# A change to a kernel

A Trainium2 kernel in raw Bass. Each change is traced through the code before it is run; then its result is given, and at the end why.

## The inputs

From the reference program:

~~~python
D_MODEL = 1024
BATCH = 1
SEQ = 256
DEPTH = 2
GRID_W = 64
CTX_LEN = 256
HEADS_A = 4
HD_A = 64
VD_A = 2 * HD_A
WIDTH_A = HEADS_A * VD_A
HEADS_B = 4
KV_HEADS_B = 2
REP_B = HEADS_B // KV_HEADS_B
HD_B = 64
WIDTH_B = HEADS_B * HD_B
WINDOW = 128
BLOCK = 128
CONV_CH = 256
CONV_K = 31
MIX_WIDTH = WIDTH_A + WIDTH_B + CONV_CH
SEG_QA = HEADS_A * 2 * HD_A
SEG_KA = HEADS_A * 2 * HD_A
SEG_VA = HEADS_A * VD_A
SEG_QB = HEADS_B * HD_B
SEG_KB = KV_HEADS_B * HD_B
SEG_VB = KV_HEADS_B * HD_B
SEG_UC = 2 * CONV_CH
IN_WIDTH = SEG_QA + SEG_KA + SEG_VA + SEG_QB + SEG_KB + SEG_VB + SEG_UC
SPLIT_POINTS = (SEG_QA,
                SEG_QA + SEG_KA,
                SEG_QA + SEG_KA + SEG_VA,
                SEG_QA + SEG_KA + SEG_VA + SEG_QB,
                SEG_QA + SEG_KA + SEG_VA + SEG_QB + SEG_KB,
                SEG_QA + SEG_KA + SEG_VA + SEG_QB + SEG_KB + SEG_VB)
N_EXPERTS = 16
N_GROUPS = 4
EXPERTS_PER_GROUP = N_EXPERTS // N_GROUPS
TOP_K = 2
def setup_inputs(seed: int = 0) -> dict:
    key = jax.random.key(seed)
    ks = jax.random.split(key, 24)
    D = D_MODEL
    def nrm(k, shape, s):
        return jax.random.normal(k, shape, jnp.float32) * s
    return {
        'x': nrm(ks[0], (BATCH, SEQ, D), 1.0),
        'c': nrm(ks[1], (BATCH, D), 1.0),
        'ctx': nrm(ks[2], (BATCH, CTX_LEN, D), 1.0),
        'c_ctx': nrm(ks[3], (D,), 1.0),
        'w_ada': nrm(ks[4], (DEPTH, D, 6 * D), 0.5 * D ** -0.5),
        'b_ada': nrm(ks[5], (DEPTH, 6 * D), 0.02),
        'g_mix': 1.0 + nrm(ks[6], (DEPTH, D), 0.05),
        'w_in': nrm(ks[7], (DEPTH, D, IN_WIDTH), D ** -0.5),
        'diff_lambda': nrm(ks[8], (DEPTH, 4, HD_A), 0.1),
        'diff_norm_g': 1.0 + nrm(ks[9], (DEPTH, VD_A), 0.05),
        'attn_sink': nrm(ks[10], (DEPTH, HEADS_B), 0.5),
        'conv_w': nrm(ks[11], (DEPTH, CONV_K, CONV_CH), CONV_K ** -0.5),
        'conv_b': nrm(ks[12], (DEPTH, CONV_CH), 0.02),
        'conv_ln_g': 1.0 + nrm(ks[13], (DEPTH, CONV_CH), 0.05),
        'conv_ln_b': nrm(ks[14], (DEPTH, CONV_CH), 0.02),
        'w_out': nrm(ks[15], (DEPTH, MIX_WIDTH, D), MIX_WIDTH ** -0.5),
        'g_ffn': 1.0 + nrm(ks[16], (DEPTH, D), 0.05),
        'router_w': nrm(ks[17], (D, N_EXPERTS), D ** -0.5),
        'router_bias': nrm(ks[18], (N_EXPERTS,), 0.01),
        'w1': nrm(ks[19], (DEPTH, N_EXPERTS, D, EXPERT_FF), D ** -0.5),
        'w3': nrm(ks[20], (DEPTH, N_EXPERTS, D, EXPERT_FF), D ** -0.5),
        'w2': nrm(ks[21], (DEPTH, N_EXPERTS, EXPERT_FF, D), EXPERT_FF ** -0.5),
        'g_final': 1.0 + nrm(ks[22], (D,), 0.05),
    }
def setup_inputs(seed=0):
    import zlib
    import numpy as np
    out = dict(_drawn_inputs(seed))
    spreads = {}
    factors = {'diff_lambda': 2.881,
     'attn_sink': 25.563,
     'conv_b': 6.345,
     'conv_ln_g': 3.389,
     'conv_ln_b': 8.0,
     'diff_norm_g': 3.422}
    for name, (base, spread) in spreads.items():
        noise = np.random.default_rng([zlib.crc32(name.encode()), seed]).standard_normal(out[name].shape)
        drawn = base * np.exp(spread * noise) if base else spread * noise
        out[name] = jnp.asarray(drawn.astype(out[name].dtype))
    for name, factor in factors.items():
        out[name] = (out[name] * factor).astype(out[name].dtype)
    return out
~~~

## The kernel

This version passes the check below. Parts that the changes do not touch are left out, as marked.

~~~python
import itertools
import math
from contextlib import ExitStack
import concourse.bass as bass
import numpy as np
from concourse import mybir
P = 128
D = 1024
KD = D // P
S_LAT = 256
S_CTX = 256
TOK = S_LAT + S_CTX
TILES = TOK // P
DEPTH = 2
GRID_W = 64
HD = 64
BLK_A, BLK_B = 4, 2
BLK = BLK_A + BLK_B
VW = 512 + 128
CH = 256
# ... lines 21 to 34 stand in the diff
WINDOW = 128
CHUNK = 512
QUADS = 6 * D // CHUNK // 4
OUT_N = D // CHUNK
RING = 6
GROUPS = 3
EXTRA = 3 * GROUPS - RING
C_ID, C_TRI, C_ONE = 0, 128, 256
C_ROPE = 384
C_MASK = C_ROPE + 2 * 128
C_I16 = C_MASK + 2 * 256
C_I4 = C_I16 + 16
C_TOK = C_I4 + 4
C_SLOT = C_TOK + TILES
C_COL = C_SLOT + P
C_LT = C_COL + CB
C_Q = C_LT + E_N * E_N
C_W = C_Q + 1
def routed(l):
    return TOK if l < DEPTH - 1 else S_LAT
def lambda_init(l):
    return 0.8 - 0.6 * math.exp(-0.3 * l)
def constants():
# ... lines 58 to 76 left out
    c[:, C_SLOT:C_SLOT + P] = r % SLOT
    c[:, C_COL:C_COL + CB] = np.arange(CB)
    e = np.arange(E_N)
    c[:, C_LT:C_LT + E_N * E_N] = (e[None, :] < e[:, None]).reshape(-1)
    c[:, C_Q] = NG * NO_ROW + r // SLOT
# ... lines 82 to 138 left out
def ring_plan():
    uses, at, front, experts = [0] * (RING + EXTRA), 0, [], []
    for l in range(DEPTH):
# ... lines 142 to 149 left out
        for e in range(E_N):
# ... lines 151 to 160 left out
    last = {j[0]: j for j in in_jobs(l)}
# ... lines 162 to 173 left out
def t_jobs(l):
    return [(n, m) for n, (_, u) in enumerate(units_of(l)) for m in range(1 if u < BLK_A else 2)]
def attention_steps(l):
    units, tj = units_of(l), t_jobs(l)
    out = [("S", 0), ("S", 1)]
    for n in range(len(units)):
        if n + 2 < len(units):
            out.append(("S", n + 2))
        out += [("T", k) for k, (a, _) in enumerate(tj) if a == n]
        out += [("O", k) for k, (a, _) in enumerate(tj) if a == n - 1]
        if units[n][1] == 2 and units[n][0] > 0:
            out.append(("M", units[n][0] - 1))
    out += [("O", k) for k, (a, _) in enumerate(tj) if a == len(units) - 1]
    out.append(("M", units[-1][0]))
    return out
def hybrid_moe_kernel(nc, A):
    fp32, i32 = mybir.dt.float32, mybir.dt.int32
# ... lines 191 to 193 left out
    with ctx:
        def sb(name, shape, dt=fp32):
            return ctx.enter_context(nc.sbuf_tensor(name, shape, dt))
        def sem(name):
            return ctx.enter_context(nc.semaphore(name))
        def sems(name, n):
            return [sem(f"{name}_{k}") for k in range(n)]
# ... lines 201 to 209 left out
        rw = sb("rw", [P, KD, E_N])
        rb = sb("rb", [P, E_N])
# ... lines 212 to 229 left out
        area = sb("area", [P, AW])
        at = [0]
        def cut(width, start=None):
            if start is not None:
                at[0] = start
            piece = area[:, at[0]:at[0] + width]
            at[0] += width
            assert at[0] <= AW, at[0]
            return piece
# ... lines 239 to 241 left out
        G = cut(2 * TOK).rearrange("p (c t) -> p c t", c=2)
# ... lines 243 to 263 left out
        H2 = cut(TILES * D).rearrange("p (t d) -> p t d", t=TILES)
        BC[1] = cut(2 * D).rearrange("p (v d) -> p v d", v=2)
        HTR_AT = at[0]
        hTr = cut(KD * P).rearrange("p (k t) -> p k t", k=KD)
        tmp = cut(2 * CHUNK).rearrange("p (b k) -> p b k", b=2)
        R_AT = at[0]
        RW = TILES * E_N
        e_s, e_b, e_v, e_t, e_eq = (cut(RW).rearrange("p (t e) -> p t e", e=E_N) for _ in range(5))
        OH = cut(2 * RW).rearrange("p (k t e) -> p k t e", k=2, e=E_N)
        oh = [OH[:, k] for k in range(2)]
        e_2 = cut(2 * RW).rearrange("p (k t e) -> p k t e", k=2, e=E_N)
        MM = cut(RW).rearrange("p (t e) -> p t e", e=E_N)
        PM = cut((TILES + 1) * E_N).rearrange("p (t e) -> p t e", e=E_N)
        hl = cut(4 * 16).rearrange("p (a g) -> p a g", a=4)
        grp, geq, gcd, gone, gneg = (cut(16).rearrange("p (t g) -> p t g", g=E_G) for _ in range(5))
        gm, cm, vm, cmk0, cmk1, w0, w1k, wsum = (cut(TILES) for _ in range(8))
        rkf = cut(2 * TILES).rearrange("p (k t) -> p k t", k=2)
        rki = cut(2 * TILES).bitcast(i32).rearrange("p (k t) -> p k t", k=2)
        ji = cut(2 * TILES).bitcast(i32).rearrange("p (k t) -> p k t", k=2)
        pi = cut(2 * TILES).bitcast(i32).rearrange("p (k t) -> p k t", k=2)
        PAY = cut(2 * TILES * 2).rearrange("p (k t w) -> p k t w", k=2, w=2)
# ... lines 285 to 303 stand in the diff
        RH = cut(2 * TILES * 2 * CB).rearrange("p (a w c) -> p a w c", w=2, c=CB)
        assert at[0] <= EX_AT
        UNIT = KD * CHUNK
        U7_AT = HTR_AT - UNIT
        piece_step = HTR_AT - EX_AT
        assert EX_AT + UNIT // 2 <= U7_AT and HTR_AT + UNIT // 2 <= R_AT and EX_AT + 2 * piece_step <= AW
        Y = cut(2 * TILES * D, 0).rearrange("p (t k d) -> p t k d", t=TILES, k=2)
        GFIN = cut(D)
        SQ = cut(TILES * D).rearrange("p (t d) -> p t d", t=TILES)
        ps = ctx.enter_context(nc.psum_tensor("ps", [P, 8, CHUNK], fp32))
        B_XT, B_GT, B_W13, B_W2 = 0, 1, 2, 3
        modD = nc.dram_tensor("mod_rows", [DEPTH, 2, 6 * D], fp32).ap()
        h2D = [nc.dram_tensor(f"h2_rows_{l}", [routed(l), D], fp32).ap() for l in range(DEPTH)]
        yD = [nc.dram_tensor(f"expert_rows_{l}", [2 * routed(l), D], fp32).ap() for l in range(DEPTH)]
        full = sems("bank_full", 8)
        evict = sems("bank_evicted", 8)
        ring_full = sems("ring_full", RING + EXTRA)
        ring_free = sems("ring_free", RING + EXTRA)
        cst_in = sem("constants_in")
        par_in = sem("parameters_in")
        x_in = sem("x_in")
# ... lines 325 to 330 left out
        bias_in = sems("bias_in", 2)
        mod_sb = sem("mod_rows_made")
        mod_out = {(l, q): sem(f"mod_rows_stored_{l}_{q}") for l in range(DEPTH) for q in (1, 2)}
# ... lines 334 to 341 left out
        ln_sq = sem("ln_squares")
        ln_v = sem("ln_variance")
        ln_r = sem("ln_rstd")
        ln_n = sem("ln_normed")
        ln_e = sem("ln_exp")
        nm_done = sems("negmax", DEPTH)
        ex_done = sems("exps_b", DEPTH)
        pr_done = sems("probs", DEPTH)
        o_ss = sems("head_squares", DEPTH)
        o_rs = sems("head_rstd", DEPTH)
        o_done = sems("heads_normed", DEPTH)
        gate_in = sems("gate_in", DEPTH)
        gate2_in = sem("ffn_gate_in")
        bc_in = sems("ffn_rows_in", DEPTH)
        bc_done = sems("ffn_scale_made", DEPTH)
        x_add = sems("residual_added", DEPTH)
        ss2 = sems("squares2", DEPTH)
        rs2 = sems("rstd2", DEPTH)
        h2_done = sems("h2_made", DEPTH)
        h2_out = sems("h2_stored", DEPTH)
        m_done = sem("choices_made")
# ... lines 363 to 369 stand in the diff
        gt_rdy = sems("gT_copied", DEPTH)
        w13_full = sems("w13_product", DEPTH)
        si_rdy = sems("silu_made", DEPTH)
# ... lines 373 to 379 stand in the diff
        pool_chain = sem("pool_chain")
        gidx_set = sems("gather_rows_set", DEPTH)
        sidx_set = sems("scatter_rows_set", DEPTH)
        sp_passed = sem("sp_waits_passed")
        pe_passed = sem("pe_waits_passed")
        pool_passed = sem("pool_waits_passed")
        fin_g = sem("final_gain_in")
        fin_o = sem("final_made")
        stored = sem("output_stored")
        def bank(key):
            return ps[:, PLAN[key][0], :]
        def claim(pe, key):
            b, u = PLAN[key]
            if u:
                pe.wait_ge(evict[b], u)
        def made(ins, key):
            ins.then_inc(full[PLAN[key][0]], 1)
        def wait_made(e, key):
            b, u = PLAN[key]
            e.wait_ge(full[b], u + 1)
        def taken(ins, key):
# ... lines 401 to 407 left out
        def hold(e, semaphore, value, passed):
            e.wait_ge(semaphore, value)
            e.sem_inc(passed, 1)
        def bar(l, k):
            return 5 * l + k
        ident = cst[:, C_ID:C_ID + P]
# ... lines 414 to 418 left out
        IN_COL = {"qa": 0, "ka": 1, "va": 2, "b": 3, "uc": 4}
# ... lines 420 to 423 left out
        def w2_of_slot(x):
            if pieces(x) == 2:
                halves = area[:, EX_AT:EX_AT + 2 * piece_step].rearrange("p (a n) -> p a n", a=2)[:, :, 0:UNIT // 2]
            else:
                halves = unit_of_slot(x).rearrange("p (a k) n -> p a (k n)", a=2)
            return halves.rearrange("p a (k n) -> p a k n", k=2)
        def slot(l, n):
            return FRONT[l][n][0]
        def use(l, n):
            return FRONT[l][n][1]
        def arrived(e, l, n):
            e.wait_ge(ring_full[slot(l, n)], 16 * (use(l, n) + 1))
        def expert_slots(l, e):
            return EXPERTS[l][0][e % GROUPS]
        def expert_uses(l, e, x, turn=0):
            return EXPERTS[l][1][x] + e // GROUPS + turn
        def pieces(x):
            return 2 if x == RING + EXTRA - 1 else 1
        def landed(l, e, x, turn=0):
            return 16 * pieces(x) * (expert_uses(l, e, x, turn) + 1)
        w_ada_v = A["w_ada"].rearrange("l (k p) n -> l p k n", p=P)
# ... lines 445 to 451 stand in the diff
            def load(l, n, src):
                if use(l, n):
                    sp.wait_ge(ring_free[slot(l, n)], use(l, n))
                if n == ("ada", 0, 2):
                    sp.wait_ge(par_in, 16 * N_PAR)
                sp.dma_start(ring[:, slot(l, n)], src).then_inc(ring_full[slot(l, n)], 16)
            sp.dma_start(X[:, 0:2], A["x"].rearrange("b (t p) d -> p (b t) d", p=P)).then_inc(x_in, 16)
            sp.dma_start(X[:, 2:4], A["ctx"].rearrange("b (t p) d -> p (b t) d", p=P)).then_inc(x_in, 16)
            for l in range(DEPTH):
                for name in front_units(l):
                    if name[0] == "ada":
                        src = w_ada_v[name[1], :, :, name[2] * CHUNK:(name[2] + 1) * CHUNK]
                    elif name[0] == "out":
                        src = w_out_v[l, :, :, name[1] * CHUNK:(name[1] + 1) * CHUNK]
                    else:
                        src = w_in_v[l, :, :, IN_COL[name[0]] * CHUNK:(IN_COL[name[0]] + 1) * CHUNK]
                    load(l, name, src)
                def load_expert(e, turn, at_e):
                    for w, x in enumerate(expert_slots(l, e)):
                        if isinstance(turn, int) and e == 2 and w == 0:
                            sp.wait_ge(x_add[l], routed(l) // P)
# ... lines 473 to 490 stand in the diff
                for e in range(GROUPS + 1):
                    load_expert(e, 0, e)
                with sp.Fori(1, (E_N - 1) // GROUPS) as i:
                    for q in range(GROUPS):
                        load_expert(1 + q, i, 3 * i + 1 + q)
                for cnd in range(routed(l) // S_LAT):
                    sp.dma_start(gate[:, cnd], modD[l, cnd:cnd + 1, 5 * D:6 * D].broadcast_to([P, D])).then_inc(gate2_in, 16)
                if l < DEPTH - 1:
                    sp.wait_ge(y_in[1], 32 * (l + 1))
        @block.gpsimd
        def _(pool):
            g = nc.gpsimd
            chain = [0]
            def link(ins):
                chain[0] += 1
                ins.then_inc(pool_chain, 1)
                pool.wait_ge(pool_chain, chain[0])
            g.memset(half[:], -0.5)
            g.memset(SC[:], 0.0)
            pool.drain().then_inc(setup, 1)
            def rsqrt(out, s_, m_, n):
# ... lines 512 to 516 left out
            def load_bias(n):
                l_, q = MODS[n]
                for j in range(4):
                    col = (4 * q + j) * CHUNK
                    pool.dma_start(bias_of(n)[32 * j:32 * j + 32, :],
                                   A["b_ada"][l_:l_ + 1, col:col + CHUNK].broadcast_to([32, CHUNK])).then_inc(bias_in[n % 2], 16)
# ... lines 523 to 527 left out
            for l in range(DEPTH):
# ... lines 529 to 547 left out
                            load_bias(n + 2)
                pass_barrier(bar(l, 2))
                if l == 0:
                    for m in mod_out.values():
                        pool.wait_ge(m, 64)
                for cnd in range(conds):
                    pool.dma_start(gate[:, cnd], modD[l, cnd:cnd + 1, 2 * D:3 * D].broadcast_to([P, D])).then_inc(gate_in[l], 16)
                for i in range(nq):
                    pool.wait_ge(o_ss[l], i + 1)
                    rsqrt(rs4[:, i % 2], ss4[:, i % 2], ms4[:, i % 2], 2 * HD).then_inc(o_rs[l], 1)
                barrier(pool, bar(l, 3))
                link(g.memset(xg[:], 0.0))
                for cnd in range(conds):
                    for v in range(2):
                        pool.dma_start(BC[cnd][:, v], modD[l, cnd:cnd + 1, (3 + v) * D:(4 + v) * D].broadcast_to([P, D])).then_inc(bc_in[l], 16)
                pool.dma_start(GF, A["g_ffn"][l:l + 1, :].broadcast_to([P, D])).then_inc(bc_in[l], 16)
                for i in range(nq):
                    pool.wait_ge(ss2[l], i + 1)
                    rsqrt(rstd[:, i:i + 1], ss[:, i:i + 1], ms[:, i:i + 1], D).then_inc(rs2[l], 1)
                pass_barrier(bar(l, 4))
                pool.wait_ge(pl_done, l + 1)
# ... lines 569 to 599 stand in the diff
                for i in range(nq):
                    pool.wait_ge(ss_done, TILES * (l + 1) + i + 1)
                    rsqrt(rstd[:, i:i + 1], ss[:, i:i + 1], ms[:, i:i + 1], D).then_inc(rs_done, 1)
                if l == DEPTH - 1:
                    barrier(pool, bar(l, 6))
        @block.scalar
        def _(act):
            s = nc.scalar
            act.dma_start(CR[0:8, :], A["c"].rearrange("b (r n) -> (b r) n", n=P)).then_inc(c_in, 16)
            act.dma_start(CR[8:16, :], A["c_ctx"].rearrange("(r n) -> r n", n=P)).then_inc(c_in, 16)
            act.dma_start(cst[:], A["cst"]).then_inc(cst_in, 16)
            def par(dst, src):
                act.dma_start(dst, src).then_inc(par_in, 16)
            for l in range(DEPTH):
                r0 = 15 * l
                for at_, name, rows in ((0, "g_mix", 8), (8, "diff_norm_g", 1), (9, "conv_b", 2), (11, "conv_ln_g", 2), (13, "conv_ln_b", 2)):
                    par(PR[r0 + at_:r0 + at_ + rows, :], A[name][l].rearrange("(r n) -> r n", n=P))
            par(CWR[0:DEPTH * KCONV, :], A["conv_w"].rearrange("l k c -> (l k) c"))
            par(DL.rearrange("p l a d -> p (l a d)"),
                A["diff_lambda"].rearrange("l a d -> (l a d)").rearrange("(o n) -> o n", o=1).broadcast_to([P, DEPTH * 4 * HD]))
            par(rw[:], A["router_w"].rearrange("(p k) e -> p k e", p=P))
            par(rb[:], A["router_bias"].rearrange("(o n) -> o n", o=1).broadcast_to([P, E_N]))
            par(sink[:].rearrange("p l h -> p (l h)"), A["attn_sink"].rearrange("l h -> (l h)").rearrange("(o n) -> o n", o=1).broadcast_to([P, DEPTH * 4]))
            act.wait_ge(c_in, 32)
            s.activation(CRS[0:16, :], CR[0:16, :], ACT.Silu).then_inc(c_silu, 1)
            for l in range(DEPTH):
# ... lines 626 to 648 left out
                def copy_T(job):
# ... lines 650 to 652 left out
                    src = bank(key).rearrange("p (b t) -> p b t", b=4)
                    cols = slice(t * P, (t + 1) * P)
                    if seg == "b":
                        if t < 2 or l == 0:
                            s.activation(qT[:, 4:6, cols], src[:, 0:2], ACT.Identity)
                        last = s.activation(kT[:, 4:6, cols], src[:, 2:4], ACT.Identity)
                    else:
                        last = s.activation((qT if seg == "qa" else kT)[:, 0:4, cols], src, ACT.Identity)
# ... lines 661 to 704 left out
                def exps(n):
# ... lines 706 to 709 left out
                    if u < BLK_A:
                        prior = [k for k, (a, _) in enumerate(tj) if a == n - 2]
# ... lines 712 to 753 left out
                def route(i):
# ... lines 755 to 764 left out
                    taken(s.activation(e_t[:, i], bank(key)[:, 0:E_N], ACT.Exp, scale=-1.0), key)
# ... lines 766 to 773 left out
                blocks = act.value_load(nb[0:1, E_N:E_N + 1], min_val=E_N, max_val=BMAX)
                with act.Fori(0, blocks) as b:
                    act.wait_ge(w13_full[l], b + 1)
                    s.activation(sg[0:64, :], ps[0:64, B_W13, 0:NW], ACT.Silu).then_inc(si_rdy[l], 1)
# ... lines 778 to 785 left out
                if l == DEPTH - 1:
                    for i in range(2):
                        act.wait_ge(fin_o, i + 1)
                        act.dma_start(A["out"].rearrange("b (t p) d -> p (b t) d", p=P)[:, i], X[:, i]).then_inc(stored, 16)
# ... lines 790 to 792 left out
        def _(dve):
# ... lines 794 to 831 left out
            for l in range(DEPTH):
# ... lines 833 to 853 left out
                def conv_taps():
                    for k in range(KCONV):
                        for c2 in range(2):
                            src = zpad[:, c2, 0:n_seq, k:k + S_LAT]
                            dst = acc[:, c2, 0:n_ln].rearrange("p (s t) -> p s t", s=n_seq)
                            w = CW[:, c2, l * KCONV + k:l * KCONV + k + 1]
                            if k == 0:
                                v.tensor_scalar(dst, src, w, PC[:, l, 9 + c2:10 + c2], ALU.mult, ALU.add)
                            else:
                                v.scalar_tensor_tensor(dst, src, w, dst, ALU.mult, ALU.add)
# ... lines 864 to 867 left out
                def conv(n):
                    for _ in range(n):
                        next(taps, None)
                def rope(job, n_heads, outs):
# ... lines 872 to 878 left out
                    xs = x_.rearrange("p (h a f) -> p h a f", a=4, f=16)
                    r1 = RT[:, 1, 0:w].rearrange("p (h a f) -> p h a f", a=4, f=16)
                    sn = cst[:, C_ROPE + t * 128 + 64:C_ROPE + t * 128 + 128].rearrange("p (a f) -> p a f", f=16).unsqueeze(1)
                    for hh in range(2):
                        v.tensor_tensor(r1[:, :, hh::2], xs[:, :, 1 - hh::2], sn[:, :, hh::2].to_broadcast([P, n_heads, 2, 16]), ALU.mult)
# ... lines 884 to 967 left out
                def maxima(n):
# ... lines 969 to 971 left out
                    pair = ps[:, 2 * b:2 * b + 2, :]
# ... lines 973 to 979 left out
                    prior = [k for k, (a, _) in enumerate(tj) if a == n - 2]
# ... lines 981 to 994 left out
                def probs(n):
# ... lines 996 to 1005 left out
                    else:
                        dve.wait_ge(ex_done[l], sum(1 for _, x_ in units[:n + 1] if x_ >= BLK_A))
# ... lines 1008 to 1080 left out
                v.tensor_tensor(T3(e_b), T3(e_s), rb[:].unsqueeze(1).to_broadcast([P, nq, E_N]), ALU.add)
# ... lines 1082 to 1117 left out
                first_max(e_v, E_N, C_I16, vm, e_eq, e_t, cmk0, oh[0])
                v.scalar_tensor_tensor(T3(e_v), T3(oh[0]), -3.0 * BIG, T3(e_v), ALU.mult, ALU.add)
                dve.drain()
                first_max(e_v, E_N, C_I16, vm, e_eq, e_t, cmk1, oh[1])
# ... lines 1122 to 1127 left out
                for k, wk in ((0, w0), (1, w1k)):
                    v.tensor_tensor(T3(e_t), T3(e_s), T3(oh[k]), ALU.mult)
                    dve.drain()
                    v.tensor_reduce(wk[:, 0:nq], T3(e_t), AX.X, ALU.add)
                    dve.drain()
                v.tensor_tensor(wsum[:, 0:nq], w0[:, 0:nq], w1k[:, 0:nq], ALU.add)
                dve.drain()
                v.reciprocal(wsum[:, 0:nq], wsum[:, 0:nq])
                dve.drain()
                for k, wk in ((0, w0), (1, w1k)):
                    v.tensor_scalar(PAY[:, k, 0:nq, 0], cst[:, C_TOK:C_TOK + nq], float(k * routed(l) - NO_ROW), None, ALU.add)
                    v.tensor_tensor(PAY[:, k, 0:nq, 1], wk[:, 0:nq], wsum[:, 0:nq], ALU.mult)
                key = ("rk", l)
                wait_made(dve, key)
                v.tensor_scalar(nbi[:], bank(key)[:, TILES * E_N:(TILES + 1) * E_N], float(SLOT - 1), float(SLOT), ALU.add, ALU.max)
                dve.drain()
                v.tensor_scalar(nb[:, 0:E_N], nbi[:], SLOT_BITS, None, ALU.arith_shift_right)
                dve.drain()
                v.tensor_tensor(lte[:], nb[:, 0:E_N].unsqueeze(1).to_broadcast([P, E_N, E_N]),
                                cst[:, C_LT:C_LT + E_N * E_N].rearrange("p (a b) -> p a b", a=E_N), ALU.mult)
                dve.drain()
# ... lines 1149 to 1154 stand in the diff
                for k in range(2):
                    v.tensor_tensor(e_2[:, k, 0:nq], T3(e_t), T3(oh[k]), ALU.mult)
                dve.drain()
                v.tensor_reduce(rkf[:, :, 0:nq], e_2[:, :, 0:nq], AX.X, ALU.add)
                dve.drain()
                v.tensor_copy(rki[:, :, 0:nq], rkf[:, :, 0:nq])
                dve.drain()
                v.tensor_scalar(ji[:, :, 0:nq], rki[:, :, 0:nq], SLOT_BITS, None, ALU.arith_shift_right)
                v.tensor_scalar(pi[:, :, 0:nq], rki[:, :, 0:nq], SLOT - 1, None, ALU.bitwise_and)
                dve.drain()
                for k in range(2):
                    v.tensor_tensor(CO[:, k * nq:(k + 1) * nq], ji[:, k, 0:nq].unsqueeze(2).to_broadcast([P, nq, CB]), consts(C_COL, CB), ALU.is_equal)
                for k in range(2):
                    v.tensor_tensor(PO[:, k * nq:(k + 1) * nq], pi[:, k, 0:nq].unsqueeze(2).to_broadcast([P, nq, P]), consts(C_SLOT, P), ALU.is_equal)
                dve.drain()
                for k in range(2):
                    for w in range(2):
                        last = v.tensor_tensor(RH[:, k * nq:(k + 1) * nq, w], CO[:, k * nq:(k + 1) * nq],
                                               PAY[:, k, 0:nq, w].unsqueeze(2).to_broadcast([P, nq, CB]), ALU.mult)
                last.then_inc(oh_done[l], 1)
                key = ("tb", l)
                wait_made(dve, key)
                v.tensor_scalar(TS[:], bank(key)[:, 0:CB], float(NG), cst[:, C_Q:C_Q + 1], ALU.mult, ALU.add)
                taken(v.tensor_copy(TW[:], bank(key)[:, CB:2 * CB]), key)
                dve.drain()
                v.tensor_scalar(TG[:], TS[:], NG * NO_ROW + NG * routed(l) - 1, None, ALU.bitwise_and)
                dve.drain().then_inc(pl_done, 1)
                barrier(dve, bar(l, 4))
                dve.drain().then_inc(nb_ready, 1)
                dve.sem_inc(y_rdy[l], 1)
                blocks = dve.value_load(nb[0:1, E_N:E_N + 1], min_val=E_N, max_val=BMAX)
# ... lines 1186 to 1196 stand in the diff
                    v.scalar_tensor_tensor(gg[0:64, :].rearrange("s (c p) -> s p c", c=NCH), sg[0:64, :].rearrange("s (p c) -> s p c", c=NCH),
                                           TW[0:64, bass.ds(b, 1)], ps[64:P, B_W13, 0:NW].rearrange("s (p c) -> s p c", c=NCH),
                                           ALU.mult, ALU.mult).then_inc(g_rdy[l], 1)
                    if not isinstance(b, int) or b:
# ... lines 1201 to 1207 stand in the diff
                dve.reg_mov(copied, PEEL - 1)
                with dve.Fori(PEEL, blocks) as b:
# ... lines 1210 to 1215 stand in the diff
                    dve.wait_ge(y_in[i], 32 * (l + 1))
                    v.tensor_tensor(Y[:, i, 0], Y[:, i, 0], Y[:, i, 1], ALU.add)
                    dve.drain()
                    v.tensor_tensor(Y[:, i, 0], Y[:, i, 0], gate[:, i // 2], ALU.mult)
                    dve.drain()
                    v.tensor_tensor(X[:, i], X[:, i], Y[:, i, 0], ALU.add).then_inc(comb[l], 1)
                if l == DEPTH - 1:
                    dve.wait_ge(fin_g, 16)
                    for i in range(2):
                        dve.wait_ge(rs_done, TILES * DEPTH + i + 1)
                        v.scalar_tensor_tensor(X[:, i], X[:, i], rstd[:, i:i + 1], GFIN, ALU.mult, ALU.mult).then_inc(fin_o, 1)
                if l == DEPTH - 1:
                    barrier(dve, bar(l, 6))
        @block.tensor
        def _(pe):
            t_ = nc.tensor
            def mm(out, lhsT, rhs, first, last_):
                return t_.matmul(out, lhsT, rhs, start=first, stop=last_)
            pe.wait_ge(cst_in, 16)
            pe.wait_ge(c_silu, 1)
            made(t_.transpose(bank(("c",))[:, 0:16], CRS[0:16, :], ident[0:16, 0:16]), ("c",))
            def parameters():
                pe.wait_ge(par_in, 16 * N_PAR)
                made(t_.transpose(bank(("par",))[:, 0:DEPTH * 15], PR[0:DEPTH * 15, :], ident[0:DEPTH * 15, 0:DEPTH * 15]), ("par",))
                nk = DEPTH * KCONV
                for c2 in range(2):
                    last = t_.transpose(bank(("cw",))[:, c2 * nk:(c2 + 1) * nk], CWR[0:nk, c2 * P:(c2 + 1) * P], ident[0:nk, 0:nk])
                made(last, ("cw",))
            def mod_columns(l):
# ... lines 1245 to 1247 left out
                for b in range(4):
                    last = t_.transpose(bank(key)[:, b * P:(b + 1) * P], mst0[:, b * P:(b + 1) * P], ident)
# ... lines 1250 to 1261 left out
            for l in range(DEPTH):
                nq = TILES if l == 0 else 2
                n_ln = TOK if l == 0 else S_LAT
                for q in range(8):
# ... lines 1266 to 1275 left out
                    for a in range(2):
                        for t in range(2):
                            last = t_.transpose(bank(key)[:, a * 256 + t * P:a * 256 + (t + 1) * P],
                                                YS[:, 2 * cnd + t, (kk + a) * P:(kk + a + 1) * P], ident)
                    made(last, key)
                barrier(pe, bar(l, 1))
                def transposes(job):
# ... lines 1283 to 1286 left out
                    for b in range(2 if job[0] == "b" and job[1] >= 2 and l else 0, 4):
                        last = t_.transpose(bank(key)[:, b * P:(b + 1) * P], stg[:, b * P:(b + 1) * P], ident)
                    made(last, key)
                def channel_sums(name):
# ... lines 1291 to 1294 left out
                    src = acc if name == "mu" else G
                    claim(pe, (name, l))
                    for c2 in range(2):
                        last = mm(bank((name, l))[:, 0:n_ln], ones, src[:, c2, 0:n_ln], c2 == 0, c2 == 1)
# ... lines 1299 to 1331 left out
                for st_ in attention_steps(l):
# ... lines 1333 to 1341 left out
                    elif what == "T":
# ... lines 1343 to 1347 left out
                        for kt in range(4 if i < 2 else 2):
                            last = t_.transpose(bank(key)[:, kt * P:(kt + 1) * P], PB[:, n % 2, m, kt * P:(kt + 1) * P], ident)
# ... lines 1350 to 1361 left out
                    else:
                        pe.wait_ge(o_done[l], x_ + 1)
                        for name, b0, b1 in (("MA", 0, 4), ("MB", 4, 6)):
                            key = (name, l, x_)
                            claim(pe, key)
                            for b in range(b0, b1):
                                last = t_.transpose(bank(key)[:, (b - b0) * P:(b - b0 + 1) * P], O[x_ % 2][:, b * P:(b + 1) * P], ident)
                            made(last, key)
                barrier(pe, bar(l, 3))
                def route(i):
                    pe.wait_ge(h2_done[l], i + 1)
                    for h in range(2):
                        key = ("h2T", l, i, h)
                        claim(pe, key)
                        for b in range(4):
                            k = 4 * h + b
                            last = t_.transpose(bank(key)[:, b * P:(b + 1) * P], H2[:, i, k * P:(k + 1) * P], ident)
# ... lines 1379 to 1383 left out
                    for k in range(KD):
                        last = mm(bank(key)[:, 0:E_N], hTr[:, k], rw[:, k], k == 0, k == KD - 1)
# ... lines 1386 to 1395 left out
                        if i == nq - 1:
                            pe.drain().then_inc(ring_free[slot(l, ("out", h))], 1)
                    if i:
                        route(i - 1)
                route(nq - 1)
                key = ("rk", l)
                pe.wait_ge(m_done, 2 * l + 1)
                claim(pe, key)
                out = bank(key)[:, 0:nq * E_N]
                mm(out, tri, MM[:, 0:nq].rearrange("p t e -> p (t e)"), True, False)
                pe.wait_ge(m_done, 2 * l + 2)
                mm(out, ones, PM[:, 0:nq].rearrange("p t e -> p (t e)"), False, True)
                made(mm(bank(key)[:, TILES * E_N:(TILES + 1) * E_N], ones, PM[:, nq], True, True), key)
                key = ("tb", l)
                pe.wait_ge(oh_done[l], 1)
                claim(pe, key)
                for a in range(2 * nq):
                    last = mm(bank(key)[:, 0:2 * CB], PO[:, a], RH[:, a].rearrange("p w c -> p (w c)"), a == 0, a == 2 * nq - 1)
                made(last, key)
                barrier(pe, bar(l, 4))
                pe.wait_ge(nb_ready, l + 1)
# ... lines 1417 to 1425 stand in the diff
                    for c in range(NCH):
                        last = t_.transpose(ps[:, B_GT, c * 64:(c + 1) * 64], gg[0:64, c * P:(c + 1) * P], ident[0:64, 0:64])
                        if c < min(len(free), NCH - 1):
                            last.then_inc(ring_free[free[c]], 1)
                    last.then_inc(gt_full[l], 1)
                    for x in free[NCH - 1:]:
                        pe.drain().then_inc(ring_free[x], 1)
                def w2_product(b, sl, until=None):
                    pe.wait_ge(gt_rdy[l], b)
                    pe.wait_ge(y_rdy[l], b)
                    if until is not None:
                        pe.wait_ge(ring_full[sl], until)
                    w = w2_of_slot(sl)
                    for k in range(4):
                        lhsT = gT[:, k % NCH, k // NCH * SLOT:(k // NCH + 1) * SLOT]
                        for j in range(NG):
                            last = mm(ps[SLOT * j:SLOT * (j + 1), B_W2, 0:NW], lhsT, w[:, k // 2, k % 2, j * NW:(j + 1) * NW], k == 0, k == 3)
                    last.then_inc(w2_full[l], 1)
                def step(slots, prev_slot, waits, free=(), first=False):
                    b = pe.snap(done)
                    if not first:
                        gT_product(b, free)
                    pe.wait_ge(xt_rdy[l], b + 1)
                    if waits:
                        for q in range(2):
                            pe.wait_ge(ring_full[slots[q]], waits[q])
                    half = NG // 2
                    for k in range(KD):
                        lhsT = xT[:, k % NCH, k // NCH * SLOT:(k // NCH + 1) * SLOT]
                        for j in range(NG):
                            last = mm(ps[SLOT * j:SLOT * (j + 1), B_W13, 0:NW], lhsT,
                                      unit_of_slot(slots[j // half])[:, k, j % half * NW:(j % half + 1) * NW], k == 0, k == KD - 1)
# ... lines 1458 to 1461 left out
                    pe.reg_add(done, done, 1)
                def expert(e, turn, at_e, first=False):
# ... lines 1464 to 1466 left out
                    if not first:
                        waits.append(landed(l, e - 1, before[2], turn))
                        free = [before[0], before[1]]
                        if not (isinstance(turn, int) and e < 2):
# ... lines 1471 to 1473 left out
                    blocks = pe.value_load(nb[0:1, bass.ds(at_e, 1)], min_val=1, max_val=TOK // SLOT)
                    step(sl, before[2], waits, free, first)
                    with pe.If(blocks > 1):
                        hold(pe, ring_full[sl[2]], landed(l, e, sl[2], turn), pe_passed)
                        with pe.Fori(1, blocks):
# ... lines 1479 to 1483 left out
                with pe.Fori(1, (E_N - 1) // GROUPS) as i:
                    for q in range(GROUPS):
                        expert(1 + q, i, 3 * i + 1 + q)
                b = pe.snap(done)
                last_e = E_N - 1
# ... lines 1489 to 1496 left out
_NAMES = ["x", "c", "ctx", "c_ctx", "w_ada", "b_ada", "g_mix", "w_in", "diff_lambda", "diff_norm_g", "attn_sink", "conv_w", "conv_b",
          "conv_ln_g", "conv_ln_b", "w_out", "g_ffn", "router_w", "router_bias", "w1", "w3", "w2", "g_final"]
def kernel(**inputs):
# ... lines 1500 to 1502 left out
    arrays, A = {}, {}
    for name in _NAMES:
        a = np.ascontiguousarray(inputs[name])
        arrays[f"in_{name}"] = a
        A[name] = nc.dram_tensor(f"in_{name}", a.shape, mybir.dt.from_np(a.dtype), kind="ExternalInput").ap()
    arrays["in_cst"] = constants()
    A["cst"] = nc.dram_tensor("in_cst", arrays["in_cst"].shape, mybir.dt.float32, kind="ExternalInput").ap()
    A["out"] = nc.dram_tensor("out", (1, S_LAT, D), mybir.dt.float32, kind="ExternalOutput").ap()
    hybrid_moe_kernel(nc, A)
    return run_bass_kernel_spmd(nc, [arrays], core_ids=[0]).results[0]["out"]
~~~

## The check

Each version is built for the chip and then run in the instruction-level simulator with its race detector on. The run must end, and the outputs must be finite and agree with the reference within bounds. A version can fail by a data race, a semaphore race, a deadlock, NaN or inf, wrong values, a read of memory that it has not written, or a refusal by the build. The simulator fills memory that was never written with NaN and refuses most reads of bytes that still belong to an earlier tile. The race detector takes semaphore waits and drains, with what follows from them, as order. Queue order serves between TensorE's matmuls and transposes, except in the row-tile case below; on another engine it does not order a compute instruction's write after an earlier compute instruction's read, whatever the distance. It also counts as data races, when nothing orders them, two engines on one PSUM bank and 32-partition quadrant, reads included; two matmuls from different row tiles of one tiling mode into one bank and quadrant; and two Pool instructions in which different Q7 cores both read or both write the same 16 partitions, the cores being counted from each operand's start partition. A wait on an engine's compute instruction covers its earlier compute instructions. Most reads of SBUF or PSUM bytes last written under another tensor's name are refused, padding included.

## Change 1, to the kernel above

~~~diff
--- before.py
+++ after.py
@@ -21,14 +21,14 @@
 KCONV = 31
 PADC = KCONV // 2
 E_N, E_G, E_F = 16, 4, 512
-SLOT = 64
+SLOT = 32
 SLOT_BITS = SLOT.bit_length() - 1
 NG = P // SLOT
 NW = D // NG
 NCH = NW // P
 BMAX = 2 * TOK // SLOT + E_N
-CB = BMAX + 1
-PEEL = 3
+CB = BMAX + 4
+PEEL = 4
 EPS = 1e-6
 BIG = 1e30
 NO_ROW = 1 << 20
@@ -285,19 +285,20 @@
         off = cut(E_N)
         lte = cut(E_N * E_N).rearrange("p (a b) -> p a b", a=E_N)
         nbi = cut(E_N).bitcast(i32)
-        nb = cut(E_N + 1).bitcast(i32)
+        nb = cut(E_N + 2).bitcast(i32)
         TG = cut(CB).bitcast(i32)
         TS = cut(CB).bitcast(i32)
         TW = cut(CB)
-        gidx = cut(1).bitcast(i32)
-        sidx = cut(1).bitcast(i32)
-        xg = cut(NW)
+        gidx = [cut(1).bitcast(i32) for _ in range(2)]
+        sidx = [cut(1).bitcast(i32) for _ in range(2)]
+        xg = cut(2 * NW)
+        xs = cut(NW)
         YM_AT = at[0]
         xT = cut(NW, 0).rearrange("p (a s) -> p a s", a=NCH)
         sg = cut(NW)
         gg = cut(NW)
         gT = cut(NCH * 64).rearrange("p (c s) -> p c s", c=NCH)
-        ym = cut(NW)
+        ym = cut(2 * NW)
         EX_AT = max(at[0], 2816)
         PO = cut(2 * TILES * P, 0).rearrange("p (a s) -> p a s", s=P)
         CO = cut(2 * TILES * CB).rearrange("p (a c) -> p a c", c=CB)
@@ -363,7 +364,8 @@
         pl_done = sem("slots_made")
         oh_done = sems("slot_choices_made", DEPTH)
         nb_ready = sem("counts_ready")
-        gath = sems("tokens_gathered", DEPTH)
+        gath = [sems(f"tokens_gathered_{l}", 2) for l in range(DEPTH)]
+        xs_rdy = sems("tokens_copied", DEPTH)
         xt_full = sems("xT_product", DEPTH)
         xt_rdy = sems("xT_copied", DEPTH)
         gt_full = sems("gT_product", DEPTH)
@@ -373,7 +375,7 @@
         g_rdy = sems("hidden_made", DEPTH)
         w2_full = sems("w2_product", DEPTH)
         y_rdy = sems("y_copied", DEPTH)
-        scat = sems("y_scattered", DEPTH)
+        scat = [sems(f"y_scattered_{l}", 2) for l in range(DEPTH)]
         dve_passed = sem("dve_waits_passed")
         y_in = sems("y_in", TILES)
         comb = sems("y_added", DEPTH)
@@ -445,7 +447,7 @@
         w_in_v = A["w_in"].rearrange("l (k p) n -> l p k n", p=P)
         w_out_v = A["w_out"].rearrange("l (k p) n -> l p k n", p=P)
         w13_v = [A[w].rearrange("l e (p k) n -> l e p k n", p=P) for w in ("w1", "w3")]
-        w2_v = A["w2"].rearrange("l e (p k) n -> l e p k n", p=P)
+        w2_v = A["w2"].rearrange("l e (a p k) n -> l e p a k n", p=P, a=2)
         block = ctx.enter_context(nc.Block())
         @block.sync
         def _(sp):
@@ -473,18 +475,18 @@
                         if isinstance(turn, int) and e == 2 and w == (1 if l < DEPTH - 1 else 2):
                             sp.wait_ge(phase, 4 * bar(l, 4))
                             sp.wait_ge(h2_out[l], 16 * (routed(l) // P))
-                            sp.wait_ge(gath[l], 16)
+                            sp.wait_ge(gath[l][0], 16)
                         n = expert_uses(l, e, x, turn)
                         if not (isinstance(turn, int) and e < 2):
                             y, ey = (expert_slots(l, e - 1)[w + 1], e - 1) if w < 2 else (expert_slots(l, e)[0], e)
                             hold(sp, ring_full[y], landed(l, ey, y, turn), sp_passed)
                         if not isinstance(n, int) or n > 0:
                             hold(sp, ring_free[x], n, sp_passed)
-                        src = w13_v[w][l, bass.ds(at_e, 1)].squeeze(0) if w < 2 else w2_v[l, bass.ds(at_e, 1)].squeeze(0).rearrange("p (a k) n -> p a k n", a=2)
+                        src = w13_v[w][l, bass.ds(at_e, 1)].squeeze(0) if w < 2 else w2_v[l, bass.ds(at_e, 1)].squeeze(0)
                         if w < 2:
                             sp.dma_start(unit_of_slot(x), src).then_inc(ring_full[x], 16)
                         elif pieces(x) == 1:
-                            sp.dma_start(w2_of_slot(x).rearrange("p a k n -> p (a k) n"), src.rearrange("p a k n -> p (a k) n")).then_inc(ring_full[x], 16)
+                            sp.dma_start(w2_of_slot(x), src).then_inc(ring_full[x], 16)
                         else:
                             for a in range(2):
                                 sp.dma_start(w2_of_slot(x)[:, a], src[:, a]).then_inc(ring_full[x], 16)
@@ -569,31 +571,33 @@
                 pool.wait_ge(h2_out[l], 16 * nq)
                 h2_rows = h2D[l].rearrange("t (q n) -> (t q) n", q=NG)
                 y_rows = yD[l].rearrange("t (q n) -> (t q) n", q=NG)
-                def gather(n):
-                    if not isinstance(n, int) or n:
-                        hold(pool, xt_full[l], n, pool_passed)
-                    g.tensor_copy(gidx, TG[:, bass.ds(n, 1)]).then_inc(gidx_set[l], 1)
+                def gather(n, r):
+                    if not isinstance(n, int) or n >= 2:
+                        hold(pool, xs_rdy[l], n - 1, pool_passed)
+                    g.tensor_copy(gidx[r], TG[:, bass.ds(n, 1)]).then_inc(gidx_set[l], 1)
                     hold(pool, gidx_set[l], n + 1, pool_passed)
-                    pool.indirect_dma_start(xg, None, h2_rows, bass.IndirectOffsetOnAxis(ap=gidx, axis=0),
-                                            bounds_check=routed(l) * NG - 1, oob_is_err=False).then_inc(gath[l], 16)
-                def scatter(m):
+                    pool.indirect_dma_start(xg[:, r * NW:(r + 1) * NW], None, h2_rows, bass.IndirectOffsetOnAxis(ap=gidx[r], axis=0),
+                                            bounds_check=routed(l) * NG - 1, oob_is_err=False).then_inc(gath[l][r], 16)
+                def scatter(m, r):
                     hold(pool, y_rdy[l], m + 2, pool_passed)
-                    g.tensor_copy(sidx, TS[:, bass.ds(m, 1)]).then_inc(sidx_set[l], 1)
+                    g.tensor_copy(sidx[r], TS[:, bass.ds(m, 1)]).then_inc(sidx_set[l], 1)
                     hold(pool, sidx_set[l], m + 1, pool_passed)
-                    pool.indirect_dma_start(y_rows, bass.IndirectOffsetOnAxis(ap=sidx, axis=0), ym, None,
-                                            bounds_check=2 * routed(l) * NG - 1, oob_is_err=False).then_inc(scat[l], 16)
+                    pool.indirect_dma_start(y_rows, bass.IndirectOffsetOnAxis(ap=sidx[r], axis=0), ym[:, r * NW:(r + 1) * NW], None,
+                                            bounds_check=2 * routed(l) * NG - 1, oob_is_err=False).then_inc(scat[l][r], 16)
                 for n in range(PEEL):
-                    gather(n)
-                blocks = pool.value_load(nb[0:1, E_N:E_N + 1], min_val=E_N, max_val=BMAX)
+                    gather(n, n % 2)
+                pairs = pool.value_load(nb[0:1, E_N + 1:E_N + 2], min_val=PEEL, max_val=BMAX // 2 + 2)
                 sent = pool.alloc_register(f"pool_blocks_{l}")
                 pool.reg_mov(sent, 0)
-                with pool.Fori(PEEL, blocks + 1) as n:
-                    gather(n)
-                    scatter(pool.snap(sent))
-                    pool.reg_add(sent, sent, 1)
-                for t in range(2):
-                    scatter(pool.snap(sent) + t)
-                hold(pool, scat[l], 16 * blocks, pool_passed)
+                with pool.Fori(PEEL // 2, pairs) as i:
+                    for r in range(2):
+                        gather(2 * i + r, r)
+                        scatter(pool.snap(sent) + r, r)
+                    pool.reg_add(sent, sent, 2)
+                for t in range(PEEL):
+                    scatter(pool.snap(sent) + t, t % 2)
+                for r in range(2):
+                    hold(pool, scat[l][r], 16 * pairs, pool_passed)
                 barrier(pool, bar(l, 5))
                 if l == DEPTH - 1:
                     pool.dma_start(GFIN, A["g_final"].rearrange("(a n) -> a n", a=1).broadcast_to([P, D])).then_inc(fin_g, 16)
@@ -1149,6 +1153,10 @@
                 v.tensor_reduce(off[:], lte[:], AX.X, ALU.add)
                 dve.drain()
                 v.tensor_tensor(nb[:, E_N:E_N + 1], off[:, E_N - 1:E_N], nb[:, E_N - 1:E_N], ALU.add)
+                dve.drain()
+                v.tensor_scalar(nbi[:, 0:1], nb[:, E_N:E_N + 1], 3.0, None, ALU.add)
+                dve.drain()
+                v.tensor_scalar(nb[:, E_N + 1:E_N + 2], nbi[:, 0:1], 1, None, ALU.arith_shift_right)
                 taken(v.scalar_tensor_tensor(T3(e_t), off[:].unsqueeze(1).to_broadcast([P, nq, E_N]), float(SLOT),
                                              bank(key)[:, 0:nq * E_N].rearrange("p (t e) -> p t e", e=E_N), ALU.mult, ALU.add), key)
                 dve.drain()
@@ -1186,11 +1194,24 @@
                 def copy_xT(b):
                     hold(dve, xt_full[l], b + 1, dve_passed)
                     v.tensor_copy(xT.rearrange("p a s -> p (a s)"), ps[:, B_XT, 0:NW]).then_inc(xt_rdy[l], 1)
+                def copy_x(n):
+                    if isinstance(n, int):
+                        dve.wait_ge(gath[l][n % 2], 16 * (n // 2) + 16)
+                        at_ = n % 2 * NW
+                    else:
+                        hold(dve, gath[l][0], 16 * ((n + 2) // 2), dve_passed)
+                        hold(dve, gath[l][1], 16 * ((n + 1) // 2), dve_passed)
+                        at_ = n % 2 * NW
+                    v.tensor_copy(xs, xg[:, bass.ds(at_, NW)]).then_inc(xs_rdy[l], 1)
                 def copy_y(m):
                     hold(dve, w2_full[l], m + 1, dve_passed)
-                    if not isinstance(m, int) or m:
-                        hold(dve, scat[l], 16 * m, dve_passed)
-                    v.tensor_copy(ym, ps[:, B_W2, :]).then_inc(y_rdy[l], 1)
+                    if isinstance(m, int):
+                        if m >= 2:
+                            dve.wait_ge(scat[l][m % 2], 16 * (m // 2))
+                    else:
+                        hold(dve, scat[l][0], 16 * (m // 2), dve_passed)
+                        hold(dve, scat[l][1], 16 * ((m - 1) // 2), dve_passed)
+                    v.tensor_copy(ym[:, bass.ds(m % 2 * NW, NW)], ps[:, B_W2, 0:NW]).then_inc(y_rdy[l], 1)
                 def step(b):
                     copy_xT(b + 1)
                     hold(dve, si_rdy[l], b + 1, dve_passed)
@@ -1201,7 +1222,10 @@
                         copy_y(b - 1)
                     hold(dve, gt_full[l], b + 1, dve_passed)
                     v.tensor_copy(gT.rearrange("p c s -> p (c s)"), ps[:, B_GT, 0:NCH * 64]).then_inc(gt_rdy[l], 1)
+                    copy_x(b + 2)
+                copy_x(0)
                 copy_xT(0)
+                copy_x(1)
                 for b in range(PEEL):
                     step(b)
                 copied = dve.alloc_register(f"dve_blocks_{l}")
@@ -1210,6 +1234,7 @@
                     step(b)
                     dve.reg_add(copied, copied, 1)
                 copy_y(dve.snap(copied))
+                dve.drain().then_inc(y_rdy[l], 3)
                 barrier(dve, bar(l, 5))
                 dve.wait_ge(gate2_in, 16 * (2 * l + conds))
                 for i in range(nq):
@@ -1417,9 +1442,9 @@
                 done = pe.alloc_register(f"pe_blocks_{l}")
                 pe.reg_mov(done, 0)
                 def token_columns(n):
-                    hold(pe, gath[l], 16 * n + 16, pe_passed)
+                    hold(pe, xs_rdy[l], n + 1, pe_passed)
                     for a in range(NCH):
-                        last = t_.transpose(ps[:, B_XT, a * P:(a + 1) * P], xg[:, a * P:(a + 1) * P], ident)
+                        last = t_.transpose(ps[:, B_XT, a * P:(a + 1) * P], xs[:, a * P:(a + 1) * P], ident)
                     last.then_inc(xt_full[l], 1)
                 def gT_product(b, free=()):
                     hold(pe, g_rdy[l], b, pe_passed)
~~~

### Trace

1. Hunks in order.
- Constants: SLOT 32, so SLOT_BITS 5, NG 4, NW 256, NCH 2, BMAX 48; CB 52, PEEL 4.
- Area cuts: `nb` gains a column, `gidx`/`sidx` become pairs, `xg` and `ym` hold two halves of NW, `xs` is new.
- Semaphores: `gath` and `scat` become pairs per layer, `xs_rdy` is new.
- `w2_v` becomes `(a p k)`; SP waits on `gath[l][0]` and loads w2 in its new view.
- Pool: gathers and scatters go in pairs, with count `nb[E_N+1]`.
- DVE: computes that count, adds `copy_x`, changes the `copy_y` waits, and ends with `y_rdy` += 3.
- PE: `token_columns` reads `xs` after `xs_rdy`.

2. Space. From R_AT the printed cuts sum to 944 + 1234 = 2178 words, and R_AT is HTR_AT + 2048. The assert on U7_AT gives HTR_AT >= 2816 + 2048 + 4096 = 8960. AW >= 2*HTR_AT - 2816, which exceeds HTR_AT + 4226. The low cuts end at 1408, so EX_AT stays 2816; PO, CO and RH need 1024 + 416 + 832 = 2272. It fits.

3. Is the weight layout still matched to the hidden layout? W13 output partition 32j+s holds columns (j % 2)*256 onward: w1 for j 0,1 and w3 for j 2,3. The halves at partitions 0 and 64 therefore still split w1 from w3. `gg[s, c*128+p]` takes column 2p+c, so f = j*256 + 2p + c. `gT[:, k % 2, k//2*32...]` meets `w[:, k//2, k%2]`, whose row is a*256 + 2p + k. They agree.

4. Token side: gathered row 4*tok+q puts columns q*256.. at partition 32q+slot. The transpose index a and group q give k = 2q+a, which is what `xT[:, k % NCH, k // NCH * SLOT...]` reads. For TG the mask keeps 4*tok+q, drops 4*routed, and leaves an empty slot at 2^22+q, beyond the bounds check. All values lie under 2^24.

5. PSUM: output tiles of 32 columns start at 0, 32, 64, 96 with K=128. Each is its own quadrant, so each `k == 0` start clears only its own bits, as the Trainium skill's PSUM page states for bank × quadrant. Matmul width is 256 and the slot-table width is 104, both within a bank.

6. The pair count. `nb[E_N]` is drained, +3 goes to `nbi`, drained, then shifted; later drains precede `pl_done`. blocks=16 gives pairs=9, blocks=17 gives 10, blocks=48 gives 25, within 26. Gathers are 2*pairs: 18, 20, 50. Columns reach 49 of 52. The unused columns were made by the same one-hot product and are out of range as row indices.

7. Gather side by hand. n=0 and n=1 go unheld into halves 0 and 1. n=2 holds `xs_rdy` >= 1, meaning `copy_x(0)` has waited `gath[0]` >= 16 and has read half 0. n=3 holds 2. For n=10, 9 increments cover `copy_x(8)`. So `xg[r]` and `gidx[r]` are reused only after the old DMA landed. `link(g.memset(xg[:], 0.0))` covers both halves for skipped rows.

8. Is single `xs` overwritten under PE? `copy_x(1)` follows `copy_xT(0)`, which holds `xt_full` >= 1; `copy_x(b+2)` follows `copy_xT(b+1)`, which holds b+2. The transposes that read the old `xs` are done. In the dynamic part n=6 needs gath[0] >= 64 and gath[1] >= 48, which are gathers 6 and 5. The last, `copy_x(blocks+1)`, has its gather for either parity.

9. Scatter waits in the loop. `copy_y(2)` waits scat[0] >= 16 (scatter 0), `copy_y(3)` scat[1] >= 16. For m=8: scat[0] >= 64, scat[1] >= 48, so scatters 6 and 5 are done. `ym[m%2]` is free, and `sidx[m%2]` is rewritten only after `y_rdy` >= m+2, hence after scatter m-2. No cycle: scatter m stands behind gather m+4, which needs `copy_x(m+2)` in step m, while `copy_y(m+2)` comes in step m+3.

10. The tail. With blocks=16 there are 18 scatters, m=0..17, and `copy_y` runs only to m=15. `y_rdy` stands at 17, and the drain lifts it to 20; scatter 17 needs 19. With blocks=17, scatter 19 needs 21, and 21 is reached. No hang; `scat[r]` ends at 16*pairs each.

11. Does scatter 16 reuse `sidx[0]` safely? Its tensor copy follows `hold(pool, y_rdy[l], 18)`, met by the drain after `copy_y(15)`. That copy waited scat[0] >= 16*7 and scat[1] >= 16*7, that is scatters up to 12 and up to 13. Scatter 14, which takes its offsets from `sidx[0]`, was waited by nobody. The `copy_y(16)` that would have waited on it does not exist. Scatter 17 against scatter 15 on `sidx[1]` has the same gap, and odd counts add m=blocks+2 against m=blocks.

12. Could another line close it? Between them Pool passes `hold(pool, sidx_set[l], 16)` on scatter 15's tensor copy. That covers earlier Pool instructions, but not completion of DMA 14; the Trainium skill's DMA page makes the completion semaphore the ordering a kernel author has. If the offset read counts as the Pool instruction's own (descriptors are generated on Q7 cores), this wait would order it. If it counts with the DMA, the write is unordered. The printed lines do not decide this.

13. A second place: with odd blocks, gather blocks+2 on `gath[1]` is consumed by no `copy_x` and no final hold. In layer 0 no wait on `gath[1]` for it then stands before layer 1's memset of `xg` and rewrite of `gidx[1]`; Pool's drain in `barrier(pool, bar(l, 5))` does. All its rows are out of bounds, so real bytes are not moved; its index read remains.

14. Scatters m-1 and m may now be in flight together. Their valid row indices are distinct, so actual bytes in `yD` are disjoint. A detector that takes the whole target would object.

15. Remaining places. In `gT_product`, free[0] rides on transpose c=0 and free[1:] on PE drains, all once. The SP wait on `gath[l][0]` is still for gather 0. `y_rdy` += 3 comes from DVE alone, and PE's waits go no higher than blocks.

16. Weighing. Arithmetic, layouts, loop waits and counts hold. The exposed place is the padding scatters, where `sidx[r]` is rewritten with DMA blocks-2 never awaited, on every block count; the stray gather comes after. The forecast is a data race, with real doubt over whether the offset read belongs to the DMA or to Pool.

Verdict before the run: it fails with a data race (chance of passing: 47 in 100).

### Result

The version failed with a data race.

~~~text
RaceCondition: Single-core race (core 0)
WRITE(area) without proper synchronization with prior op READ(area) that updates y_scattered_0_1 to 304, but this WRITE only waited on y_scattered_0_1 >= 288.
Prior Instruction I-676 :  PL DMACopy out=[dt.float32@expert_rows_0_set:[[256, 4096], [1, 256]]] in=[dt.float32@area_set+1152:[[15736, 128], [1, 256]], dt.int32@area_set+12673:[[15736, 128], [1, 1]], R[Pool_val_4095_674]] queue=qPoolDynamic mode=Copy oob_is_err=False cce_op=AluOpType.bypass single_packet=False ant_dge_precooked=False  update:S[y_scattered_0_1]+=16
Current Instruction I-713 :  PL TensorCopy out=[dt.int32@area_set+12673:[[15736, 128], [1, 1]]] in=[dt.int32@area_set:R[Pool_tmp_727][[15736, 128], [1, 1]]]  update:S[scatter_rows_set_0]++1
~~~

## Trying a fix

Step 11 found it. 304 = 16*19 is scatter 37, reading `sidx[1]`; scatter 39 rewrites it after `copy_y(38)` waited only 288, so blocks is 39. The tail must wait on scatter m-2 itself. Step 13's stray gather gets a final hold too.

~~~diff
--- before.py
+++ after.py
@@ -596,6 +596,8 @@
                     pool.reg_add(sent, sent, 2)
                 for t in range(PEEL):
+                    hold(pool, scat[l][t % 2], 16 * (pairs - 2 + t // 2), pool_passed)
                     scatter(pool.snap(sent) + t, t % 2)
                 for r in range(2):
+                    hold(pool, gath[l][r], 16 * pairs, pool_passed)
                     hold(pool, scat[l][r], 16 * pairs, pool_passed)
                 barrier(pool, bar(l, 5))
~~~

The loop sends pairs-2 scatters on each semaphore, so tail scatter t has exactly pairs-2+t//2 predecessors there; its hold counts them all and cannot hang. Each gather semaphore receives pairs increments, so the final hold is reachable and covers the stray gather before the barrier. Space and numbers stay unchanged. The remaining risk is a later fault in layer 1 or after the barrier that this race hid. Chance of passing: 84 in 100.

The patched version ran through, but was refused by a rule of the check.

~~~text
negative_wait: it waits on a semaphore against a negative constant, or a register that may be negative, for which a chip waits for ever: leave such a wait out: ['Pool_tmp_1012', 'Pool_tmp_1076', 'Pool_tmp_682', 'Pool_tmp_746']
~~~

### A second try, on top of the first

The run went through, so the first fault is gone and its cause was right; the patch fell short in form. The message names registers waited on that may be negative: `Pool_tmp_682`, `Pool_tmp_746`, `Pool_tmp_1012` and `Pool_tmp_1076`, likely two per layer. The first patch likely made them: `16 * (pairs - 2 + t // 2)` has two distinct values over the four `t`, each a loaded register less a constant. `pairs` is at least PEEL = 4, so the true values are positive, but the subtraction leaves that open to the rule. The repair must wait for the same counts without subtracting. `sent` starts at 0 and gains 2 in each of the pairs - 2 turns, so `8 * sent` equals 16*(pairs - 2). The scatters already wait on sums built from `sent`, which the message does not name separately.

~~~diff
--- before.py
+++ after.py
@@ -596,5 +596,5 @@
                     pool.reg_add(sent, sent, 2)
                 for t in range(PEEL):
-                    hold(pool, scat[l][t % 2], 16 * (pairs - 2 + t // 2), pool_passed)
+                    hold(pool, scat[l][t % 2], 8 * pool.snap(sent) + 16 * (t // 2), pool_passed)
                     scatter(pool.snap(sent) + t, t % 2)
                 for r in range(2):
~~~

With 39 blocks, `pairs` is 21 and `sent` is 38, so the tail waits are 304, 304, 320 and 320, the same counts as before. The order that closed the race stays, and nothing can hang. The new value only multiplies and adds to a register that never falls below 0. The risk is that the rule cannot bound the snapped register either, or that the four names belong to another wait. Chance of passing: 87 in 100.

The patched version passed the check.

The run confirms that the tail holds close the race and that the new form meets the rule on negative waits; the patched version was not run on a chip. The two patches together cure the fault. The second patch waits for the same counts as the first: `pairs` is loaded with a minimum of 4, so the first form was never negative, and the new form changes only what the check can bound. The first tail hold, and with an even block count the second, repeats an order that `copy_y` already gave. Padding scatters on one slot no longer overlap. The need of the final hold on `gath[l][r]` is not proven.

## Why change 1 failed

The deciding rule comes from the first message: the offset read belongs to the DMA until its semaphore arrives. The Trainium skill's DMA page likewise gives the completion semaphore as the order. Before the change every scatter waited for its own `copy_y`, which had waited for the previous scatter, so `y_rdy` carried that order. When the chip reads the offsets is not shown; an early overwrite could make a real scatter skip its rows.

The second refusal has its own rule: a wait value must not come from a register that may be negative.

The trace in hindsight. The forecast of a data race was right, and step 11 decided it. Its example of blocks=16 recounts correctly, and the message shows the same pattern in an odd count. Step 12 left open, as a guess about the checker, whether the offset read belongs to the DMA; the result settles that it does. The stray gather of step 13 is awaited in the patched version, but no message named it. The paired scatters of step 14 still stand there, and the check did not object to them. Their effect on a chip is not run.

To carry over. When trailing padding iterations are released by one bulk increment in place of per-iteration ones, check which buffer-reuse waits rode on the skipped iterations. Here the index tile of an indirect DMA needs that DMA's completion before it is rewritten. A wait's count must also be one that the check can see is never negative: here a sum built on a counter that starts at 0 was accepted, and a loaded value less a constant was not.
